# A change to a kernel

A Trainium2 kernel in raw Bass. Each change is traced through the code before it is run; then its result is given, and at the end why.

## The inputs

From the reference program:

~~~python
D_MODEL = 1024
BATCH = 1
SEQ = 512
DEPTH = 1
GRID_W = 64
CTX_LEN = 256
N_MIXERS = 2
N_CONV_LAYERS = (DEPTH + N_MIXERS - 1) // N_MIXERS
N_DELTA_LAYERS = DEPTH // N_MIXERS
CONV_WIDTH = 31
DN_HEADS = 8
DN_HEAD_DIM = D_MODEL // DN_HEADS
DN_SHORT_CONV = 5
DN_CHUNK = 64
N_DIRS = 2
DN_QKV = 3 * D_MODEL
DN_IN = 4 * D_MODEL + 2 * N_DIRS * DN_HEADS
FFN_HIDDEN = 4 * D_MODEL
EPS = 1e-6
DEPTH_2 = 2
N_DIFF_HEADS = 6
DIFF_HEAD_DIM = 64
DIFF_V_DIM = 2 * DIFF_HEAD_DIM
N_FOURIER_GROUPS = 4
FOURIER_GROUP_DIM = 64
ATTN_QK_W = N_DIFF_HEADS * 2 * DIFF_HEAD_DIM
ATTN_V_W = N_DIFF_HEADS * DIFF_V_DIM
FOURIER_W = N_FOURIER_GROUPS * FOURIER_GROUP_DIM
EVEN_IN_W = 2 * ATTN_QK_W + ATTN_V_W + FOURIER_W
EVEN_MIX_W = ATTN_V_W + FOURIER_W
CONV_K = 3
N_EXPERTS = 16
EC_CAPACITY_FACTOR = 2
D_EXPERT = 1024
ROPE_BASE = 10000.0
Q_BLOCK = 128
N_EVEN = (DEPTH_2 + 1) // 2
N_ODD = DEPTH_2 // 2
_drawn_inputs = setup_inputs
def setup_inputs(seed=0):
    out = dict(first_inputs(seed))
    for name, value in second_inputs(seed + 1).items():
        if name != "x":
            out[name + "_2"] = value
    return out
def setup_inputs(seed=0):
    import zlib
    import numpy as np
    out = dict(_drawn_inputs(seed))
    spreads = {}
    factors = {'norm1_g': 8.0,
     'norm2_g': 4.751,
     'conv_b_pw1': 8.0,
     'conv_b_dw': 6.403,
     'conv_ln_g': 8.0,
     'conv_ln_b': 8.0,
     'conv_b_pw2': 6.919,
     'norm_mix_2': 4.344,
     'norm_ffn_2': 5.709,
     'attn_q_norm_2': 8.0,
     'attn_k_norm_2': 8.0,
     'lam_q2_2': 3.125,
     'lam_k2_2': 2.686,
     'attn_subln_2': 8.0}
    for name, (base, spread) in spreads.items():
        noise = np.random.default_rng([zlib.crc32(name.encode()), seed]).standard_normal(out[name].shape)
        drawn = base * np.exp(spread * noise) if base else spread * noise
        out[name] = __import__('jax').numpy.asarray(drawn.astype(out[name].dtype))
    for name, factor in factors.items():
        out[name] = (out[name] * factor).astype(out[name].dtype)
    return out
~~~

## The kernel

This version passes the check below. Parts that the changes do not touch are left out, as marked.

~~~python
from contextlib import ExitStack
import numpy as np
import concourse.bass as bass
from concourse import mybir
F32 = mybir.dt.float32
ALU = mybir.AluOpType
ACT = mybir.ActivationFunctionType
AX = mybir.AxisListType
P = 128
D = 1024
DT = D // P
N = 512
NT = N // P
# ... lines 14 to 23 left out
QKW = HEADS * 2 * HD
E = 16
CAP = 2 * N // E
PAIRS = E // 2
# ... lines 28 to 47 left out
for _n, _w in (("ident", 128), ("ones_d", 128), ("ones_v", 128), ("ones_h", 128), ("rope", 128), ("dft_d", 256),
# ... lines 49 to 52 left out
def constants():
# ... lines 54 to 57 left out
    put("ident", np.eye(P))
# ... lines 59 to 80 left out
def block_kernel(nc, A, out):
# ... lines 82 to 87 left out
    def tiles(engines):
        t0 = len(tile_by)
        tile_by.extend(engines)
        return t0
    def add(src, release, slot=None):
        n = len(stream)
        stream.append((src, n % RING if slot is None else slot))
# ... lines 95 to 98 left out
    T_X = tiles(["dve"] * 8)
    T_V = tiles(["dve"] * 2)
    B_MOD = {0: add_mod(0)}
    T_PW1 = tiles(["act"] * 16)
# ... lines 103 to 111 left out
    T_PW2 = tiles(["act"] * 8)
    B_PW2 = [add(blk(A["conv_w_pw2"][0], 0, b * N), ("tile_done", T_PW2 + 4 * b + 4)) for b in range(2)]
    T_W1, T_W2, B_W1, B_W2 = {}, {}, {}, {}
    for half in range(2):
        T_W1[half] = tiles(["act"] * 16)
        T_W2[half] = tiles(["dve"] * 8)
# ... lines 118 to 122 left out
        for nh in range(2):
            for kq in range(2):
                B_W2[half].append(add(blk(A["mlp_w2"][0], half * 2048 + kq * D, nh * N),
                                      ("tile_done", T_W2[half] + 4 * nh + 4)))
    T_C = tiles(["dve"] * 8)
    B_IN = []
    units = []
    IN_ORDER = [[("q", i) for i in range(4)],
                [("q", 4), ("q", 5), ("k", 0), ("k", 1), ("c", 0), ("c", 1)],
                [("k", i) for i in range(2, 6)] + [("c", i) for i in range(2, 6)],
                [("v", i) for i in range(NT + CT)],
                [("w", i) for i in range(NT + CT)] + [("f", 0), ("f", 1)]]
    in_tiles = []
    for b, order in enumerate(IN_ORDER):
        for kind, i in order:
            t = tiles(["dve" if kind == "f" else "act"])
            in_tiles.append((b, kind, i, t))
            if kind in "qkc":
                units.append((kind, i, t))
        assert (len(stream) - 58) < 5 and len(stream) >= 58
        B_IN.append(add(blk(A["attn_w_in_2"][0], 0, b * N), ("tile_done", t + 1), 4 + b % 2))
    T_F1 = tiles(["dve"] * 4)
    T_F2 = tiles(["dve"] * 2)
    B_CS = add(blk(A["dft_n"], 0, 0), ("tile_done", T_F2 + 2), 5)
    T_WO = tiles(["dve"] * 8)
    B_WO = [add(blk(A["attn_w_out_2"][0], 0, b * N), ("tile_done", T_WO + 4 * b + 4), 4 + b) for b in range(2)]
    FIRST = len(stream)
# ... lines 150 to 161 stand in the diff
            T_O[j] = tiles(["act", "dve", "dve"])
    for half in range(2):
        last = T_O[4 * half + 3]
        for pos, part in enumerate((1, 2, 0)):
            order_o.append((part, half))
            add(blk(A["conv_w_in_2"][0], 0, part * D + half * N), ("tile_done", last + pos + 1))
    T_OO = tiles(["dve"] * 8)
    for b in range(2):
        add(blk(A["conv_w_out_2"][0], 0, b * N), ("tile_done", T_OO + 4 * b + 4))
    add_route(1)
    T_OUT = tiles(["dve"] * 8)
# ... lines 173 to 179 left out
    for n, (src, slot) in enumerate(stream):
# ... lines 181 to 189 left out
    tile_free = []
    for e in tile_by:
        count[e] += 1
        tile_free.append((e, count[e]))
    with ExitStack() as ctx:
        def sb(name, shape, dt=F32):
            return ctx.enter_context(nc.sbuf_tensor(name, shape, dt))
        S = {}
# ... lines 198 to 200 left out
        psum = ctx.enter_context(nc.psum_tensor("psum", [P, 8, 512], F32))
        STAT, MISC = 6, 7
        ring = sb("ring", [P, RING * BLK])
        xT = sb("xT", [P, DT, N])
        hT = sb("hT", [P, DT, N])
# ... lines 206 to 224 left out
        rw = sb("rw", [P, 2, DT, E])
        small = sb("small", [P, 32])
        logits = sb("logits", [P, NT, E])
        aff = sb("aff", [P, NT, E])
        pos = sb("pos", [P, NT, E])
        top8 = sb("top8", [E, 8])
# ... lines 231 to 233 left out
        ident, cos, sin = const("ident"), const("cos"), const("sin")
# ... lines 235 to 245 left out
        x_tok = hT[:, :, :].rearrange("p a b -> p (a b)").rearrange("p (t d) -> p t d", t=NT)
# ... lines 247 to 255 left out
        vtok = carve(ring, 2 * BLK, NT + CT, QKW)
# ... lines 257 to 261 left out
        dft1 = carve(arena, 4096, NT, 512)
# ... lines 263 to 271 left out
        h_tok = carve(arena, 0, NT, D)
        xsT = carve(arena, 4096, DT, P)
        sel = carve(arena, 5120, NT, 2, CAP)
        gsel = carve(arena, 5632, NT, 2, CAP)
# ... lines 276 to 280 left out
        lgT, affT, left = (carve(arena, 10752 + N * m, N)[0:E, :] for m in range(3))
        out_tok = carve(arena, 0, NT, D)
        landed = [sem(f"landed{i}") for i in range(RING)]
        for name in (
            "vec_in", "x_in", "ctx_in", "const_in", "small_in", "stored",
            "tile_done", "act_free", "dve_free", "act_link", "dve_link", "pool_link", "pads_zero",
            "tap_ready", "tap_added", "c_silu", "mod_row", "mod_row_sb", "mod_turned", "mod_raw_ready", "mod_ready",
            "sq_ready", "sq_used", "rms_ready", "scaled", "h_ready",
            "u_ready", "conv_done", "mean_done", "mean_sb", "centered",
            "x_pw2", "x_moe", "gains", "hid_ready", "lam_sum", "lam_exp", "qk_in",
# ... lines 291 to 293 left out
            "soft_exp", "aff_ready", "pos_ready", "acc_zero",
# ... lines 295 to 299 left out
        FREE = {"act": S["act_free"], "dve": S["dve_free"]}
        def emptied(t0):
            return lambda j: (FREE[tile_free[t0 + j][0]], tile_free[t0 + j][1])
# ... lines 303 to 310 left out
        NORM1, LN, NORM2, FINAL, CTXN, MIX0, FFN0, MIX1, FFN1 = range(9)
        BIASED = {NORM1: 0, LN: 1, NORM2: 2, CTXN: 3, MIX0: 4, FFN0: 5, MIX1: 6, FFN1: 7}
        block = ctx.enter_context(nc.Block())
        @block.sync
        def _(sp):
            def load(n):
                src, slot = stream[n]
# ... lines 318 to 320 left out
                sp.dma_start(slot_ap(slot), src).then_inc(landed[slot], 16)
            def load_experts(layer):
# ... lines 323 to 331 left out
                with sp.Fori(0, PAIRS) as i:
# ... lines 333 to 336 left out
                    for m, (w, half, name, value) in enumerate(plan):
                        sp.wait_ge(S[name], value)
                        for e in range(2):
                            slot = (s0 + 2 * m + e) % RING
                            src = w[bass.ds(2 * i + e, 1), :, :, half * N:(half + 1) * N]
                            sp.dma_start(slot_ap(slot), src.rearrange("e p k n -> p (e k) n"))\
# ... lines 343 to 349 left out
            for n in range(FIRST, SECOND):
                if prev_of[n] is not None and n < FIRST + RING:
                    sp.wait_ge(S["down_done"], 2 * PAIRS + 1)
                    src, slot = stream[n]
                    sp.dma_start(slot_ap(slot), src).then_inc(landed[slot], 16)
# ... lines 355 to 357 left out
            for t in range(NT):
                sp.wait_ge(*emptied(T_OUT)(2 * t + 1))
                sp.dma_start(out[0, t * P:(t + 1) * P, :], out_tok[:, t, :]).then_inc(S["stored"], 16)
            sp.wait_ge(S["stored"], 16 * NT)
        @block.gpsimd
        def _(pool):
# ... lines 364 to 373 left out
            def mod_bias(rnd):
                a, r = divmod(rnd, 3)
# ... lines 376 to 378 left out
                for m, v in enumerate(slots):
# ... lines 380 to 395 left out
            for m, j in enumerate(POOL_CONV):
# ... lines 397 to 406 left out
            mod_bias(2)
            made.append(len(made) + 1)
            pool.tensor_tensor(gain[:, 7, :], modv[:, 0, 16:24], vecT[:, COL["b_pw2"]:COL["b_pw2"] + 8], ALU.mult)\
                .then_inc(S["gains"], 1)
            make_gain(1, 0, 32, ("norm2_g", 0))
            for rnd in range(3, 9):
                mod_bias(rnd)
                if rnd == 5:
                    make_gain(2, 1, 8, ("mix_g", 0))
                    make_gain(3, 2, 8, ("mix_g", 0))
                    make_gain(4, 1, 32, ("ffn_g", 0))
# ... lines 418 to 424 stand in the diff
            S_ = S
            g0 = [("c", 0), ("c_2", 8), ("norm2_g", 32), ("norm1_g", 24), ("conv_b_pw1", 48), ("conv_b_dw", 64),
                  ("conv_ln_g", 72), ("conv_ln_b", 80), ("conv_b_pw2", 88)]
            n_vec = 0
            def rows(dst, src):
                nonlocal n_vec
                act.dma_start(dst, src).then_inc(S_["vec_in"], 16)
                n_vec += 1
            for name, at in g0:
                w = A[name].shape[1] // P
                rows(vec_rows[at:at + w, 0, :], A[name][0].rearrange("(r p) -> r p", p=P))
# ... lines 436 to 442 left out
            for m, name in enumerate(("attn_q_norm_2", "attn_k_norm_2")):
# ... lines 444 to 448 left out
            rows(vec_rows[48:128, 2, :], taps[0:80])
            rows(vec_rows[0:128, 3, :], taps[80:208])
            rows(vec_rows[0:40, 4, :], taps[208:248])
            assert n_vec == N_VEC
            for m, name in enumerate(("lam_q1_2", "lam_k1_2", "lam_q2_2", "lam_k2_2")):
                act.dma_start(lam_in[:, m, :], A[name][0].partition_broadcast(P)).then_inc(S_["small_in"], 16)
            for layer in range(2):
                act.dma_start(rw[:, layer, :, :], A["router_w_2"][layer].rearrange("(k p) e -> p k e", p=P))\
                    .then_inc(S_["small_in"], 16)
            link_n = [0]
            def link(ins):
                link_n[0] += 1
                ins.then_inc(S["act_link"], 1)
                act.wait_ge(S["act_link"], link_n[0])
            def squares(n, src, ready, width=N):
                for j in range(DT):
                    g = DT * n + j
                    act.wait_ge(*ready(j))
                    if g >= 2:
                        act.wait_ge(S["sq_used"], g - 1)
                    act.activation(sq[:, g % 2, 0:width], src[:, j, :], ACT.Square).then_inc(S["sq_ready"], 1)
            def root(n, width=N):
                act.wait_ge(S["sq_used"], DT * n + DT)
                if n:
                    act.wait_ge(S["scaled"], DT * n)
                act.activation(rms[:, 0:width], psum[:, STAT, 0:width], ACT.Sqrt, bias=eps[:, 0:1])\
                    .then_inc(S["rms_ready"], 1)
            def shift(n, dst, bias, func=ACT.Identity):
                for j in range(DT):
                    act.wait_ge(S["scaled"], DT * n + j + 1)
                    act.activation(dst[:, j, :], dst[:, j, :], func, bias=bias[:, j:j + 1]).then_inc(S["h_ready"], 1)
            def mod_row(rnd):
                act.wait_ge(S["mod_row"], rnd + 1)
                act.activation(mod_rows[:, :], psum[:, MISC, :], ACT.Copy).then_inc(S["mod_row_sb"], 1)
            def mod_turned(rnd):
# ... lines 484 to 486 left out
                for m, c in enumerate(picks):
                    act.activation(mod_raw[:, rnd, m, :].rearrange("p (q j) -> p q j", q=4), view[:, :, :, c], ACT.Copy)\
# ... lines 489 to 493 left out
            act.wait_ge(FREE["dve"], T_V + 2)
# ... lines 495 to 497 left out
            squares(NORM1, xT, emptied(T_X))
# ... lines 499 to 502 left out
            shift(NORM1, hT, modv[:, 0, 0:8])
            def pw1(j):
                for m, dst in enumerate((glu_s, glu_a)):
                    t = T_PW1 + 2 * j + m
                    act.wait_ge(S["tile_done"], t + 1)
# ... lines 508 to 510 left out
                    act.activation(dst[:, j % 2, :], psum[:, t % 6, :], ACT.Sigmoid if m == 0 else ACT.Identity,
                                   bias=vecT[:, col:col + 1]).then_inc(FREE["act"], 1)
# ... lines 513 to 516 left out
            for m, j in enumerate(POOL_CONV):
                for k in range(TAPS):
# ... lines 519 to 533 left out
                    else:
                        act.activation(dst, u, ACT.Copy, scale=w).then_inc(S["tap_ready"], 1)
            act.wait_ge(S["mean_done"], 1)
            act.activation(tmp[:, 0, :], psum[:, STAT, :], ACT.Copy).then_inc(S["mean_sb"], 1)
            squares(LN, cv, lambda j: (S["centered"], j + 1))
            root(LN)
            shift(LN, hT, vecT[:, COL["ln_b"]:COL["ln_b"] + 8], ACT.Silu)
            act.wait_ge(S["gains"], 2)
            for j in range(DT):
                t = T_PW2 + j
                act.wait_ge(S["tile_done"], t + 1)
                if j >= 2:
                    act.wait_ge(S["x_pw2"], j - 1)
                act.activation(tmp[:, j % 2, :], psum[:, t % 6, :], ACT.Identity, bias=gain[:, 7, j:j + 1],
                               scale=modv[:, 0, 16 + j:17 + j]).then_inc(FREE["act"], 1)
            squares(NORM2, xT, lambda j: (S["x_pw2"], j + 1))
            root(NORM2)
            shift(NORM2, hT, modv[:, 0, 24:32])
            act.dma_start(ctx_tok[:, :, :], A["ctx_2"][0].rearrange("(t p) d -> p t d", p=P))\
                .then_inc(S["ctx_in"], 16)
            for half in range(2):
                for m in range(16):
                    t = T_W1[half] + m
                    act.wait_ge(S["tile_done"], t + 1)
                    act.activation(hid[:, m, :], psum[:, t % 6, :], ACT.Relu).then_inc(FREE["act"], 1)
                    if m in (3, 7, 11):
                        mod_row(3 + 3 * half + m // 4)
                    if m in (4, 8, 12):
                        mod_turned(3 + 3 * half + m // 4 - 1)
            squares(FINAL, xT, emptied(T_W2[1]))
            root(FINAL)
            squares(CTXN, xcT, emptied(T_C), NC)
            root(CTXN, NC)
            shift(CTXN, hcT, modv[:, 2, 0:8])
            squares(MIX0, xT, lambda j: (S["scaled"], DT * FINAL + j + 1))
            root(MIX0)
            shift(MIX0, hT, modv[:, 1, 0:8])
            act.wait_ge(S["lam_sum"], 2)
            act.activation(lam[:, 2:4], lam[:, 0:2], ACT.Exp).then_inc(S["lam_exp"], 1)
            def unit_in(u):
                kind, i, t = units[u]
                w = NC if kind == "c" else N
                act.wait_ge(S["tile_done"], t + 1)
# ... lines 577 to 580 left out
                act.activation(qs[:, u % 4, 0:w], psum[:, t % 6, 0:w], ACT.Copy).then_inc(S["qk_in"], 1)
                act.activation(sq[:, u % 2, 0:w], psum[:, t % 6, 0:w], ACT.Square).then_inc(FREE["act"], 1)
# ... lines 583 to 589 left out
            for b, kind, i, t in in_tiles:
# ... lines 591 to 595 left out
                elif kind in "vw":
# ... lines 597 to 599 left out
                    act.wait_ge(S["tile_done"], t + 1)
                    if kind == "v":
                        dst, src = vtok[:, i, 0:N], psum[:, t % 6, :]
                    else:
                        dst, src = vtok[:, i, N:QKW], psum[:, t % 6, 0:QKW - N]
                    act.activation(dst, src, ACT.Copy).then_inc(FREE["act"], 1)
# ... lines 606 to 614 left out
            def turn_in(it):
# ... lines 616 to 619 left out
                act.activation(aT[:, 0:4, m * P:(m + 1) * P], psum[:, 6, :].rearrange("p (a b) -> p a b", a=4),
                               ACT.Copy).then_inc(S["aT_sb"], 1)
                act.activation(aT[:, 4:6, m * P:(m + 1) * P], psum[:, 7, 0:256].rearrange("p (a b) -> p a b", a=2),
                               ACT.Copy).then_inc(S["aT_sb"], 1)
            def head_out(h):
# ... lines 625 to 627 left out
                act.activation(o_sb, psum[:, 7, :], ACT.Copy).then_inc(S["o_in"], 1)
# ... lines 629 to 633 left out
            for it in range(4 * HEADS):
                if it + 1 < 4 * HEADS:
                    exps(it + 1)
                if it and it % 4 == 0:
                    head_out(it // 4 - 1)
                if it > 4 and it % 4 == 1:
                    head_root(it // 4 - 1)
                turn_in(it)
            head_out(HEADS - 1)
            head_root(HEADS - 1)
            squares(FFN0, xT, emptied(T_WO))
# ... lines 645 to 652 stand in the diff
                    act.wait_ge(S["gathered"], 2 * n + 1)
                    act.activation(xsT[:, 0:4, :], psum[:, 6, :].rearrange("p (a b) -> p a b", a=4), ACT.Copy)\
                        .then_inc(S["xs_act"], 1)
                    act.wait_ge(S["gate_done"], 2 * n + 1)
                    act.wait_ge(S["a_ready"], 2 * n + 1)
                    act.activation(sil[:, 0, :], psum[:, 0, :], ACT.Silu).then_inc(S["sil_ready"], 1)
                    act.wait_ge(S["gselT_done"], n + 2)
                    act.activation(gselT, psum[:, 6, :], ACT.Copy).then_inc(S["gselT_sb"], 1)
                    act.wait_ge(S["gate_done"], 2 * n + 2)
                    act.activation(sil[:, 1, :], psum[:, 1, :], ACT.Silu).then_inc(S["sil_ready"], 1)
                    act.wait_ge(S["aT_done"], 2 * n + 1)
                    act.activation(aeT[:, 0:4, :], psum[:, 6, :].rearrange("p (a b) -> p a b", a=4), ACT.Copy)\
                        .then_inc(S["aT_act"], 1)
                    act.wait_ge(S["down_done"], 2 * n + 2)
                    act.activation(y_sb[:, 0:N], psum[:, 4, :], ACT.Copy).then_inc(S["y_act"], 1)
            softmax(0)
            experts(0)
            squares(MIX1, xT, lambda j: (S["x_moe"], j + 1))
            root(MIX1)
            act.wait_ge(S["mod_ready"], 9)
            shift(MIX1, hT, modv[:, 3, 0:8])
            for j in range(DT):
                t = T_O[j]
                act.wait_ge(S["tile_done"], t + 1)
                if j >= 2:
                    act.wait_ge(*emptied(T_O[j - 2] + 1)(0))
                act.activation(cg[:, j % 2, :], psum[:, t % 6, :], ACT.Copy).then_inc(FREE["act"], 1)
            squares(FFN1, xT, emptied(T_OO))
            root(FFN1)
            shift(FFN1, hT, modv[:, 3, 24:32])
# ... lines 683 to 685 left out
        def _(pe):
            def begin(t):
                if t >= 6:
                    e, v = tile_free[t - 6]
                    pe.wait_ge(FREE[e], v)
                return psum[:, t % 6, :]
            def dense(t, w, col, src, kts, width=N, start=True, stop=True, ready=None):
                bank = psum[:, t % 6, :]
                for k in range(kts):
                    if ready is not None:
                        pe.wait_ge(*(ready(k) if callable(ready) else (S[ready[0]], ready[1] + k + 1)))
                    ins = pe.matmul(bank[:, 0:width], w[:, k, col:col + P], src(k), start=start and k == 0,
                                    stop=stop and k == kts - 1)
                return ins
            def turn_tile(t, parts, ready=None):
                bank = begin(t)
                if ready is not None:
                    pe.wait_ge(*ready)
                for m, (src, p) in enumerate(parts):
# ... lines 705 to 714 stand in the diff
                                    stop=j == DT - 1)
                    ins.then_inc(S["sq_used"], 1)
            def mod_gemv(rnd):
                ws = [arrived(pe, n) for n in B_MOD[rnd]]
                if rnd == 0:
                    pe.wait_ge(S["c_silu"], 1)
                else:
                    pe.wait_ge(S["mod_raw_ready"], rnd)
                for k in range(DT):
                    for q in range(4):
                        ins = pe.matmul(psum[32 * q:32 * q + 32, MISC, :], cpad[:, k, :], ws[q][:, k, :],
                                        start=k == 0, stop=k == DT - 1, skip_group_check=True)
                ins.then_inc(S["mod_row"], 1)
            def mod_turn(rnd):
                pe.wait_ge(S["mod_row_sb"], rnd + 1)
                for j in range(4):
                    ins = pe.transpose(psum[:, MISC, j * P:(j + 1) * P], mod_rows[:, j * P:(j + 1) * P], ident)
# ... lines 732 to 736 left out
            for j in range(DT):
                turn_tile(T_X + j, [(x_tok[:, t, j * P:(j + 1) * P], P) for t in range(NT)])
            pe.wait_ge(S["vec_in"], 16 * N_VEC)
            turn_tile(T_V, [(vec_rows[0:VEC_ROWS[g], g, :], VEC_ROWS[g]) for g in range(4)])
            turn_tile(T_V + 1, [(vec_rows[0:VEC_ROWS[4], 4, :], VEC_ROWS[4])])
            norm_stat(NORM1)
            mod_gemv(0)
            mod_turn(0)
            def pw1(j):
                ws = B_PW1[j // 4]
                for m in range(2):
                    t = T_PW1 + 2 * j + m
                    begin(t)
                    w = arrived(pe, ws[m])
                    dense(t, w, (j % 4) * P, lambda k: hT[:, k, :], DT,
                          ready=("h_ready", 0) if j == 0 and m == 0 else None).then_inc(S["tile_done"], 1)
# ... lines 753 to 760 left out
            pe.wait_ge(S["rms_ready"], 1)
            n_dve = n_pool = 0
            for m, j in enumerate(CONV_ORDER):
                if j in POOL_CONV:
                    n_pool += 1
                    pe.wait_ge(S["tap_added"], TAPS * n_pool)
                else:
                    n_dve += 1
                    pe.wait_ge(S["conv_done"], n_dve)
                ins = pe.matmul(psum[:, STAT, :], const("ones_d"), cv[:, j, :], start=m == 0, stop=m == DT - 1)
            ins.then_inc(S["mean_done"], 1)
            pe.wait_ge(S["mean_sb"], 1)
            norm_stat(LN)
            for j in range(DT):
                t = T_PW2 + j
                begin(t)
# ... lines 777 to 783 stand in the diff
                    begin(t)
                    w = arrived(pe, B_W1[half][m // 4])
                    dense(t, w, (m % 4) * P, lambda k: hT[:, k, :], DT,
                          ready=("h_ready", 16) if (half, m) == (0, 0) else None).then_inc(S["tile_done"], 1)
                    if m in (3, 7, 11):
                        mod_gemv(3 + 3 * half + m // 4)
                    if m in (4, 8, 12):
                        mod_turn(3 + 3 * half + m // 4 - 1)
                for nh in range(2):
                    for kq in range(2):
                        w = arrived(pe, B_W2[half][2 * nh + kq])
                        for j in range(4):
                            t = T_W2[half] + 4 * nh + j
                            if kq == 0:
                                begin(t)
                            ins = dense(t, w, j * P, lambda k: hid[:, 8 * kq + k, :], DT, start=kq == 0, stop=kq == 1,
# ... lines 800 to 809 stand in the diff
                w = NC if units[u][0] == "c" else N
                pe.wait_ge(FREE["act"], tile_free[units[u][2]][1])
                if u:
                    pe.wait_ge(S["qk_rms"], u)
                else:
                    pe.wait_ge(S["rms_ready"], MIX0 + 1)
                pe.matmul(psum[:, STAT, 0:w], const("ones_h"), sq[:, u % 2, 0:w], start=True, stop=True)\
                    .then_inc(S["qk_stat"], 1)
            rotated = [0]
            def unit_rotate(u):
                if units[u][0] == "c":
# ... lines 821 to 829 left out
            first = True
            for b, kind, i, t in in_tiles:
                begin(t)
                w = arrived(pe, B_IN[b])
                if kind in "qkf":
                    col = {"q": i * P, "k": QKW + i * P, "f": 2 * QKW + QKW + i * P}[kind] - b * N
                    ins = dense(t, w, col, lambda k: hT[:, k, :], DT, ready=("h_ready", 32) if first else None)
                    first = False
                elif kind == "c":
                    ins = dense(t, w, QKW + i * P - b * N, lambda k: hcT[:, k, :], DT, width=NC)
                else:
                    width = N if kind == "v" else QKW - N
                    for k in range(DT):
                        src = hT[:, k, i * P:(i + 1) * P] if i < NT else hcT[:, k, (i - NT) * P:(i - NT + 1) * P]
                        ins = pe.matmul(psum[:, t % 6, 0:width], src, w[:, k, 0:width], start=k == 0, stop=k == DT - 1)
                ins.then_inc(S["tile_done"], 1)
# ... lines 846 to 857 left out
            for t in range(NT):
                begin(T_F1 + t)
                pe.wait_ge(*emptied(in_tiles[-1][3])(0))
                for ft in range(2):
                    ins = pe.matmul(psum[:, (T_F1 + t) % 6, 256 * ft:256 * ft + 256], fT[:, ft, t * P:(t + 1) * P],
                                    const("dft_d"), start=ft == 0, stop=ft == 1, skip_group_check=True)
                ins.then_inc(S["tile_done"], 1)
            w = arrived(pe, B_CS)
            for ft in range(2):
                begin(T_F2 + ft)
                pe.wait_ge(*emptied(T_F1)(3))
                for m in range(2 * NT):
                    t, part = m % NT, m // NT
                    ins = pe.matmul(psum[:, (T_F2 + ft) % 6, :], dft1[:, t, 256 * ft + P * part:256 * ft + P * part + P],
                                    w[:, m, :], start=m == 0, stop=m == 2 * NT - 1)
                ins.then_inc(S["tile_done"], 1)
            for e in ("act", "dve"):
                pe.wait_ge(FREE[e], [v for x, v in tile_free[:T_F2 + 2] if x == e][-1])
            pe.wait_ge(S["qk_done"], len(units))
            def scores(it):
                h, m = divmod(it, 4)
# ... lines 879 to 881 left out
                for c, lo, hi, bank, at in ((0, N, NK, 1, 0), (1, 0, N, 2, 0), (0, 0, N, 0, 0), (1, N, NK, 1, 256)):
                    if at:
                        pe.wait_ge(S["score_half"], it + 1)
                    ins = pe.matmul(psum[:, banks + bank, at:at + hi - lo], qT[64 * c:64 * c + 64, h, m * P:(m + 1) * P],
                                    kT[64 * c:64 * c + 64, h, lo:hi], start=True, stop=True, skip_group_check=True)
                    if bank == 1:
                        ins.then_inc(S["scores" if at else "score_half"], 1)
            def attn_turn(it):
# ... lines 890 to 894 left out
                for k in range(6):
                    if k == 4 and it and it % 4 == 0:
                        pe.wait_ge(S["o_in"], 2 * (it // 4))
                    ins = pe.transpose(psum[:, 6 + k // 4, (k % 4) * P:(k % 4 + 1) * P],
                                       attn[:, it % 2, k * P:(k + 1) * P], ident)
# ... lines 900 to 919 left out
                    head_stat(it // 4 - 1)
                attn_turn(it)
            values(HEADS - 1)
            head_stat(HEADS - 1)
            for j in range(DT):
                t = T_WO + j
                if j == 0:
                    pe.wait_ge(S["aT_sb"], 8 * HEADS)
                    pe.wait_ge(S["o_rms"], HEADS)
                    pe.wait_ge(S["o_ready"], HEADS)
                else:
# ... lines 931 to 969 stand in the diff
                    n = i + PAIRS * layer
                    def pair(m):
                        got = []
                        for e in range(2):
                            slot = (s0 + 2 * m + e) % RING
                            before = MOE_LOADS[layer][slot]
                            pe.wait_ge(landed[slot], 32 * i + 16 * (before + (2 * m + e) // RING + 1))
                            got.append(slot_ap(slot))
                        return got
                    def products(bank, m, src, name):
                        wa, wb = pair(m)
                        for k in range(DT):
                            for e, w in enumerate((wa, wb)):
                                ins = pe.matmul(psum[64 * e:64 * e + 64, bank, :], src[:, k, 64 * e:64 * e + 64],
                                                w[:, k, :], start=k == 0, stop=k == DT - 1, skip_group_check=True)
# ... lines 985 to 987 left out
                    for fj in range(DT):
                        for tt in range(NT):
                            ins = pe.matmul(psum[:, 6 + fj // 4, (fj % 4) * P:(fj % 4 + 1) * P],
                                            h_tok[:, tt, fj * P:(fj + 1) * P],
                                            sel[:, tt, :, :].rearrange("p a b -> p (a b)"),
                                            start=tt == 0, stop=tt == NT - 1)
# ... lines 994 to 1000 left out
                    for tt in range(NT):
                        ins = pe.transpose(psum[:, 6, tt * P:(tt + 1) * P],
                                           gsel[:, tt, :, :].rearrange("p a b -> p (a b)"), ident)
# ... lines 1004 to 1008 left out
                    for half in range(2):
                        pe.wait_ge(S["a_ready"], 2 * n + 2 + half)
                        for j in range(4):
                            ins = pe.transpose(psum[:, 6 + half, j * P:(j + 1) * P],
                                               act_e[:, half, j * P:(j + 1) * P], ident)
# ... lines 1014 to 1030 left out
            norm_stat(MIX1)
            oo = FIRST
            def mixed_at(k):
                return emptied(T_O[k] + 2)(0)
            for j in range(DT):
                for m in range(3):
                    t = T_O[j] + m
                    begin(t)
                    w = arrived(pe, oo + 3 * (j // 4) + m)
                    dense(t, w, (j % 4) * P, lambda k: hT[:, k, :], DT,
                          ready=("h_ready", 8 * BIASED[MIX1]) if (j, m) == (0, 0) else None)\
                        .then_inc(S["tile_done"], 1)
            for j in range(DT):
                t = T_OO + j
                begin(t)
# ... lines 1046 to 1052 stand in the diff
                tt, half = divmod(m, 2)
                turn_tile(T_OUT + m, [(xT[:, 4 * half + j, tt * P:(tt + 1) * P], P) for j in range(4)],
                          ready=(S["x_moe"], 16))
        @block.vector
        def _(dve):
            link_n = [0]
            def link(ins):
                link_n[0] += 1
                ins.then_inc(S["dve_link"], 1)
                dve.wait_ge(S["dve_link"], link_n[0])
            def scale(n, src, dst, gains, width=N):
                if n:
                    dve.wait_ge(S["scaled"], DT * n)
                dve.wait_ge(S["rms_ready"], n + 1)
                link(dve.reciprocal(rstd[:, 0:width], rms[:, 0:width]))
                for j in range(DT):
                    ins = dve.scalar_tensor_tensor(out=dst[:, j, :], in0=src[:, j, :], scalar=gains[:, j:j + 1],
                                                   in1=rstd[:, 0:width], op0=ALU.mult, op1=ALU.mult)
# ... lines 1071 to 1073 left out
            def add_to_x(t, g, j):
                dve.wait_ge(S["tile_done"], t + 1)
                dve.scalar_tensor_tensor(out=xT[:, j, :], in0=psum[:, t % 6, :], scalar=g[:, j:j + 1],
                                         in1=xT[:, j, :], op0=ALU.mult, op1=ALU.add).then_inc(FREE["dve"], 1)
            for name in ("a_ready", "y_dve", "acc_added"):
                dve.sem_inc(S[name], 1)
            for j in range(DT):
                dve.wait_ge(S["tile_done"], T_X + j + 1)
                dve.tensor_copy(xT[:, j, :], psum[:, (T_X + j) % 6, :]).then_inc(FREE["dve"], 1)
            dve.wait_ge(S["tile_done"], T_V + 1)
# ... lines 1084 to 1088 left out
            ins.then_inc(FREE["dve"], 1)
            dve.wait_ge(S["tile_done"], T_V + 2)
            dve.tensor_copy(vecT[:, 4 * P:4 * P + VEC_ROWS[4]], psum[:, (T_V + 1) % 6, 0:VEC_ROWS[4]])\
                .then_inc(FREE["dve"], 1)
            dve.wait_ge(FREE["dve"], T_V + 2)
# ... lines 1094 to 1103 left out
            scale(NORM1, xT, hT, gain[:, 0, :])
            def glu(j):
                dve.wait_ge(*emptied(T_PW1 + 2 * j)(1))
# ... lines 1107 to 1139 left out
            scale(LN, cv, hT, vec("ln_g"))
            for j in range(DT):
                dve.wait_ge(FREE["act"], tile_free[T_PW2 + j][1])
                dve.tensor_tensor(xT[:, j, :], xT[:, j, :], tmp[:, j % 2, :], ALU.add).then_inc(S["x_pw2"], 1)
            dve.wait_ge(S["gains"], 3)
            scale(NORM2, xT, hT, gain[:, 1, :])
            for half in range(2):
                for m in range(16):
                    dve.wait_ge(FREE["act"], tile_free[T_W1[half] + m][1])
# ... lines 1149 to 1151 left out
            for j in range(DT):
                t = T_C + j
                dve.wait_ge(S["tile_done"], t + 1)
                dve.tensor_copy(xcT[:, j, :], psum[:, t % 6, 0:NC]).then_inc(FREE["dve"], 1)
            scale(FINAL, xT, xT, vec("final_g"))
            dve.wait_ge(FREE["dve"], tile_free[T_C + 7][1])
            dve.wait_ge(S["gains"], 8)
            scale(CTXN, xcT, hcT, gain[:, 3, :], NC)
            scale(MIX0, xT, hT, gain[:, 2, :])
# ... lines 1161 to 1192 left out
            for b, kind, i, t in in_tiles:
                if kind == "f":
                    dve.wait_ge(S["tile_done"], t + 1)
                    dve.tensor_copy(fT[:, i, :], psum[:, t % 6, :]).then_inc(FREE["dve"], 1)
            for t in range(NT):
                dve.wait_ge(S["tile_done"], T_F1 + t + 1)
                dve.tensor_copy(dft1[:, t, :], psum[:, (T_F1 + t) % 6, :]).then_inc(FREE["dve"], 1)
            for ft in range(2):
                dve.wait_ge(S["tile_done"], T_F2 + ft + 1)
                dve.tensor_copy(hT[:, HEADS + ft, :], psum[:, (T_F2 + ft) % 6, :]).then_inc(FREE["dve"], 1)
# ... lines 1203 to 1227 left out
            def head_norm(h):
                dve.wait_ge(S["o_rms"], h + 1)
                link(dve.reciprocal(rstd[:, :], rms[:, :]))
                dve.scalar_tensor_tensor(out=hT[:, h, :], in0=o_sb, scalar=gqk[:, 2:3], in1=rstd[:, :], op0=ALU.mult,
                                         op1=ALU.mult).then_inc(S["o_ready"], 1)
                dve.wait_ge(S["o_ready"], h + 1)
            softmax_max(0)
            for it in range(4 * HEADS):
                if it + 1 < 4 * HEADS:
                    softmax_max(it + 1)
                combine(it)
                if it > 4 and it % 4 == 1:
                    head_norm(it // 4 - 1)
            head_norm(HEADS - 1)
            for j in range(DT):
# ... lines 1243 to 1262 stand in the diff
                link(dve.tensor_reduce(small[:, 20:24], aff[:, :, :], AX.X, ALU.add))
# ... lines 1264 to 1272 stand in the diff
                link(dve.tensor_scalar(affT[:, :], left[:, :], 0.0, None, ALU.is_lt))
# ... lines 1274 to 1283 stand in the diff
                def each(src, i):
                    return src[:, :, bass.ds(2 * i, 2)].unsqueeze(3).to_broadcast([P, NT, 2, CAP])
                with dve.Fori(0, PAIRS) as i:
                    n = i + PAIRS * layer
                    dve.wait_ge(S["gselT_done"], n + 1)
                    dve.tensor_tensor(sel, iota, each(pos, i), ALU.is_equal).then_inc(S["sel_ready"], 1)
                    dve.wait_ge(S["sel_ready"], n + 1)
                    dve.tensor_tensor(gsel, sel, each(aff, i), ALU.mult).then_inc(S["gsel_ready"], 1)
                    dve.wait_ge(S["gathered"], 2 * n + 2)
                    dve.tensor_copy(xsT[:, 4:8, :], psum[:, 7, :].rearrange("p (a b) -> p a b", a=4))\
                        .then_inc(S["xs_dve"], 1)
# ... lines 1295 to 1304 left out
                    for fj in range(DT):
                        dve.wait_ge(S["scattered"], 8 * n + fj + 1)
                        dve.tensor_tensor(hT[:, fj, :], hT[:, fj, :], psum[:, 6 + fj % 2, :], ALU.add)\
# ... lines 1308 to 1310 left out
                for j in range(DT):
                    dve.scalar_tensor_tensor(out=xT[:, j, :], in0=hT[:, j, :], scalar=modv[:, v, 40 + j:41 + j],
                                             in1=xT[:, j, :], op0=ALU.mult, op1=ALU.add).then_inc(S["x_moe"], 1)
# ... lines 1314 to 1316 left out
            scale(MIX1, xT, hT, gain[:, 5, :])
            dve.memset(zpad[:, 0:1], 0.0)
            link(dve.memset(zpad[:, N + 1:N + 2], 0.0))
            for j in range(DT):
                t = T_O[j]
                dve.wait_ge(S["tile_done"], t + 2)
                dve.wait_ge(FREE["act"], tile_free[t][1])
                dve.tensor_tensor(zpad[:, 1:N + 1], psum[:, (t + 1) % 6, :], cg[:, j % 2, :], ALU.mult)\
                    .then_inc(FREE["dve"], 1)
                dve.wait_ge(FREE["dve"], tile_free[t + 1][1])
# ... lines 1327 to 1333 left out
                dve.wait_ge(S["tile_done"], t + 3)
                dve.tensor_tensor(mixed[:, j, :], psum[:, (t + 2) % 6, :], zc, ALU.mult).then_inc(FREE["dve"], 1)
            for j in range(DT):
                add_to_x(T_OO + j, modv[:, 3, 16:24], j)
            scale(FFN1, xT, hT, gain[:, 6, :])
            route_all(1)
            experts(1)
            for m in range(8):
                tt, half = divmod(m, 2)
                t = T_OUT + m
                dve.wait_ge(S["tile_done"], t + 1)
                dve.tensor_copy(out_tok[:, tt, half * N:(half + 1) * N], psum[:, t % 6, :]).then_inc(FREE["dve"], 1)
# ... lines 1346 to 1365 left out
~~~

## The check

Each version is built for the chip and then run in the instruction-level simulator with its race detector on. The run must end, and the outputs must be finite and agree with the reference within bounds. A version can fail by a data race, a semaphore race, a deadlock, NaN or inf, wrong values, a read of memory that it has not written, or a refusal by the build. The simulator fills memory that was never written with NaN and refuses most reads of bytes that still belong to an earlier tile.

## Change 1, to the kernel above

~~~diff
--- before.py
+++ after.py
@@ -150,12 +150,14 @@
     assert FIRST % RING == 0
     T_O = {}
     order_o = []
-    T_R, T_H = {}, {}
+    T_LOG, T_H, T_AFF, T_POS = {}, {}, {}, {}
     def add_route(layer):
-        logits_t = tiles(["dve"])
-        T_H[layer] = tiles(["dve"] * 8)
-        turns = tiles(["dve"] * 3)
-        T_R[layer] = [logits_t, turns, turns + 1, turns + 2]
+        T_LOG[layer] = tiles(["dve"])
+        first = tiles(["act"] * 4)
+        T_AFF[layer] = tiles(["dve"])
+        then = tiles(["act"] * 4)
+        T_H[layer] = [first + m for m in range(4)] + [then + m for m in range(4)]
+        T_POS[layer] = tiles(["dve"])
     add_route(0)
     for half in range(2):
         for j in range(4 * half, 4 * half + 4):
@@ -418,7 +420,7 @@
             make_gain(5, 3, 8, ("mix_g", 8))
             make_gain(6, 3, 32, ("ffn_g", 8))
             for layer in range(2):
-                pool.wait_ge(*emptied(T_H[layer])(7))
+                pool.wait_ge(*emptied(T_H[layer][7])(0))
                 pool.memset(hT[:, :, :], 0.0).then_inc(S["acc_zero"], 1)
         @block.scalar
         def _(act):
@@ -645,8 +647,13 @@
             root(FFN0)
             shift(FFN0, hT, modv[:, 1, 24:32])
             def softmax(layer):
-                act.wait_ge(*emptied(T_R[layer][1])(0))
+                act.wait_ge(*emptied(T_LOG[layer])(0))
                 act.activation(aff[:, :, :], logits[:, :, :], ACT.Exp).then_inc(S["soft_exp"], 1)
+                for m, t in enumerate(T_H[layer]):
+                    tt, half = divmod(m, 2)
+                    act.wait_ge(S["tile_done"], t + 1)
+                    act.activation(h_tok[:, tt, half * N:(half + 1) * N], psum[:, t % 6, :], ACT.Copy)\
+                        .then_inc(FREE["act"], 1)
             def experts(layer):
                 with act.Fori(0, PAIRS) as i:
                     n = i + PAIRS * layer
@@ -705,10 +712,10 @@
                     w = src.shape[-1]
                     ins = pe.transpose(bank[0:w, m * P:m * P + p], src, ident[0:p, 0:p])
                 ins.then_inc(S["tile_done"], 1)
-            def norm_stat(n, width=N):
-                if n:
-                    pe.wait_ge(S["rms_ready"], n)
-                for j in range(DT):
+            def norm_stat(n, width=N, js=range(DT)):
+                for j in js:
+                    if n and j == 0:
+                        pe.wait_ge(S["rms_ready"], n)
                     g = DT * n + j
                     pe.wait_ge(S["sq_ready"], g + 1)
                     ins = pe.matmul(psum[:, STAT, 0:width], const("ones_d"), sq[:, g % 2, 0:width], start=j == 0,
@@ -777,7 +784,8 @@
                 w = arrived(pe, B_PW2[j // 4])
                 dense(t, w, (j % 4) * P, lambda k: hT[:, k, :], DT,
                       ready=("h_ready", 8) if j == 0 else None).then_inc(S["tile_done"], 1)
-            norm_stat(NORM2)
+                norm_stat(NORM2, js=[j - 1] if j else [])
+            norm_stat(NORM2, js=[DT - 1])
             for half in range(2):
                 for m in range(16):
                     t = T_W1[half] + m
@@ -800,10 +808,11 @@
                                         ready=("hid_ready", 16 * half + 8 * kq) if nh == 0 and j == 0 else None)
                             if kq == 1:
                                 ins.then_inc(S["tile_done"], 1)
+                                norm_stat(FINAL, js=[4 * nh + j - 1] if half == 1 and nh + j else [])
+            norm_stat(FINAL, js=[DT - 1])
             pe.wait_ge(S["ctx_in"], 16)
             for j in range(DT):
                 turn_tile(T_C + j, [(ctx_tok[:, t, j * P:(j + 1) * P], P) for t in range(CT)])
-            norm_stat(FINAL)
             norm_stat(CTXN, NC)
             norm_stat(MIX0)
             def unit_stat(u):
@@ -931,39 +940,33 @@
                     begin(t)
                 w = arrived(pe, B_WO[j // 4])
                 dense(t, w, (j % 4) * P, lambda k: hT[:, k, :], DT).then_inc(S["tile_done"], 1)
-            norm_stat(FFN0)
+                norm_stat(FFN0, js=[j - 1] if j else [])
+            norm_stat(FFN0, js=[DT - 1])
             def route(layer):
                 n = FFN0 if layer == 0 else FFN1
-                t = T_R[layer][0]
+                t = T_LOG[layer]
                 begin(t)
                 for k in range(DT):
                     pe.wait_ge(S["h_ready"], 8 * BIASED[n] + k + 1)
-                    ins = pe.matmul(psum[0:E, t % 6, :], rw[:, layer, k, :], hT[:, k, :], start=k == 0, stop=k == DT - 1)
+                    for tt in range(NT):
+                        ins = pe.matmul(psum[:, t % 6, tt * E:(tt + 1) * E], hT[:, k, tt * P:(tt + 1) * P],
+                                        rw[:, layer, k, :], start=k == 0, stop=k == DT - 1, skip_group_check=True)
                 ins.then_inc(S["tile_done"], 1)
                 for m in range(8):
+                    if m == 4:
+                        turn_tile(T_AFF[layer], [(aff[:, tt, :], P) for tt in range(NT)],
+                                  ready=(S["aff_ready"], layer + 1))
                     tt, half = divmod(m, 2)
-                    turn_tile(T_H[layer] + m, [(hT[:, 4 * half + j, tt * P:(tt + 1) * P], P) for j in range(4)])
-                t = T_R[layer][1] - 1
-                pe.wait_ge(FREE["dve"], tile_free[T_R[layer][0]][1])
-                begin(t + 1)
+                    turn_tile(T_H[layer][m], [(hT[:, 4 * half + j, tt * P:(tt + 1) * P], P) for j in range(4)])
+                pe.wait_ge(S["pos_ready"], layer + 1)
+                begin(T_POS[layer])
                 for m in range(NT):
-                    ins = pe.transpose(psum[:, (t + 1) % 6, m * E:(m + 1) * E], lgT[:, m * P:(m + 1) * P],
-                                       ident[0:E, 0:E])
-                ins.then_inc(S["tile_done"], 1)
-                pe.wait_ge(S["aff_ready"], layer + 1)
-                begin(t + 2)
-                for m in range(NT):
-                    ins = pe.transpose(psum[0:E, (t + 2) % 6, m * P:(m + 1) * P], aff[:, m, :], ident)
-                ins.then_inc(S["tile_done"], 1)
-                pe.wait_ge(S["pos_ready"], layer + 1)
-                begin(t + 3)
-                for m in range(NT):
-                    ins = pe.transpose(psum[:, (t + 3) % 6, m * E:(m + 1) * E], left[:, m * P:(m + 1) * P],
+                    ins = pe.transpose(psum[:, T_POS[layer] % 6, m * E:(m + 1) * E], left[:, m * P:(m + 1) * P],
                                        ident[0:E, 0:E])
                 ins.then_inc(S["tile_done"], 1)
             def experts(layer):
                 s0 = 0 if layer == 0 else SECOND % RING
-                t = T_R[layer][3]
+                t = T_POS[layer]
                 for e in ("act", "dve"):
                     pe.wait_ge(FREE[e], [v for x, v in tile_free[:t + 1] if x == e][-1])
                 with pe.Fori(0, PAIRS) as i:
@@ -1046,7 +1049,8 @@
                 w = arrived(pe, oo + 6 + j // 4)
                 dense(t, w, (j % 4) * P, lambda k: mixed[:, k, :], DT,
                       ready=mixed_at if j == 0 else None).then_inc(S["tile_done"], 1)
-            norm_stat(FFN1)
+                norm_stat(FFN1, js=[j - 1] if j else [])
+            norm_stat(FFN1, js=[DT - 1])
             route(1)
             experts(1)
             for m in range(8):
@@ -1243,20 +1247,12 @@
                 add_to_x(T_WO + j, modv[:, 1, 16:24], j)
             scale(FFN0, xT, hT, gain[:, 4, :])
             def route_all(layer):
-                t = T_R[layer][1] - 1
                 lt = logits[:, :, :]
                 def wide(ap):
                     return ap.unsqueeze(2).to_broadcast([P, NT, E])
-                t0 = T_R[layer][0]
-                dve.wait_ge(S["tile_done"], t0 + 1)
-                dve.tensor_copy(lgT[:, :], psum[0:E, t0 % 6, :]).then_inc(FREE["dve"], 1)
-                for m in range(8):
-                    tt, half = divmod(m, 2)
-                    dve.wait_ge(S["tile_done"], T_H[layer] + m + 1)
-                    dve.tensor_copy(h_tok[:, tt, half * N:(half + 1) * N], psum[:, (T_H[layer] + m) % 6, :])\
-                        .then_inc(FREE["dve"], 1)
-                dve.wait_ge(S["tile_done"], t + 2)
-                ps = psum[:, (t + 1) % 6, 0:NT * E].rearrange("p (a b) -> p a b", a=NT)
+                t = T_LOG[layer]
+                dve.wait_ge(S["tile_done"], t + 1)
+                ps = psum[:, t % 6, 0:NT * E].rearrange("p (a b) -> p a b", a=NT)
                 link(dve.tensor_reduce(small[:, 16:20], ps, AX.X, ALU.max))
                 dve.tensor_tensor(lt, ps, wide(small[:, 16:20]), ALU.subtract).then_inc(FREE["dve"], 1)
                 dve.wait_ge(S["soft_exp"], layer + 1)
@@ -1264,9 +1260,10 @@
                 link(dve.reciprocal(small[:, 24:28], small[:, 20:24]))
                 dve.tensor_tensor(aff[:, :, :], aff[:, :, :], wide(small[:, 24:28]), ALU.mult)\
                     .then_inc(S["aff_ready"], 1)
-                dve.wait_ge(S["tile_done"], t + 3)
-                dve.tensor_copy(left[:, :], psum[0:E, (t + 2) % 6, :]).then_inc(FREE["dve"], 1)
-                dve.wait_ge(FREE["dve"], tile_free[t + 2][1])
+                t = T_AFF[layer]
+                dve.wait_ge(S["tile_done"], t + 1)
+                dve.tensor_copy(left[:, :], psum[0:E, t % 6, :]).then_inc(FREE["dve"], 1)
+                dve.wait_ge(*emptied(t)(0))
                 for r in range(CAP // 8):
                     link(dve.max(top8[:, :], left[:, :]))
                     link(dve.match_replace(left[:, :], top8[:, :], left[:, :], -1.0))
@@ -1274,10 +1271,11 @@
                 link(dve.tensor_tensor_scan(lgT[:, :], one[0:E, :].to_broadcast([E, N]), affT[:, :], 0.0, ALU.mult,
                                             ALU.add))
                 dve.tensor_tensor(left[:, :], lgT[:, :], affT[:, :], ALU.mult).then_inc(S["pos_ready"], 1)
-                dve.wait_ge(S["tile_done"], t + 4)
-                dve.tensor_copy(pos[:, :, :], psum[:, (t + 3) % 6, 0:NT * E].rearrange("p (a b) -> p a b", a=NT))\
+                t = T_POS[layer]
+                dve.wait_ge(S["tile_done"], t + 1)
+                dve.tensor_copy(pos[:, :, :], psum[:, t % 6, 0:NT * E].rearrange("p (a b) -> p a b", a=NT))\
                     .then_inc(FREE["dve"], 1)
-                dve.wait_ge(FREE["dve"], tile_free[t + 3][1])
+                dve.wait_ge(*emptied(t)(0))
                 dve.wait_ge(S["acc_zero"], layer + 1)
             def experts(layer):
                 iota = const("iota").unsqueeze(1).unsqueeze(1).to_broadcast([P, NT, 2, CAP])
~~~

### Trace

1. Hunks in order.
 - Tile tables: `T_R` becomes `T_LOG`, `T_AFF`, `T_POS`. `T_H[layer]` becomes a list of eight tiles, now freed by act. Eleven tiles per layer replace twelve.
 - Pool: the memset of `hT` waits on `emptied(T_H[layer][7])(0)`.
 - Scalar `softmax`: waits on `T_LOG`, runs Exp, then makes eight copies into `h_tok`, counted on `act_free`.
 - `norm_stat`: gains `js`; the `rms_ready` wait is made only at j == 0. Bank 6 (STAT), `sq_ready`, `sq_used`.
 - PE, PW2 loop: `norm_stat(NORM2, js=[j - 1])` inside the loop, the last one after it.
 - PE, W2 loop: the same for FINAL; the later full call is removed.
 - PE, WO loop: the same for FFN0. `route`: logits as four column groups of one bank, with tokens on partitions; aff turned in the middle of the `T_H` tiles; the `lgT` turn removed.
 - PE, OO loop: the same for FFN1.
 - Vector `route_all`: reads logits directly from PSUM; the copies to `lgT` and `h_tok` are removed; tile names renewed.

2. Tile order. With `T_LOG` = t0, the list is first = t0+1..t0+4 (act), `T_AFF` = t0+5 (dve), then = t0+6..t0+9 (act), `T_POS` = t0+10 (dve). PE issues `T_LOG`, `T_H[0..3]`, `T_AFF` at m == 4, `T_H[4..7]`, `T_POS`: the same order, so `tile_done` counts fit. Dve frees t0, t0+5, t0+10 in program order, and act frees its eight in order. `begin(t0+6)` needs t0 freed by the dve subtraction, which comes before Exp. `begin(t0+10)` needs t0+4, freed by act's fourth copy.

3. Does the route chain close a cycle? PE stops at `T_AFF` on `aff_ready`, which dve gives after `soft_exp`. Act gives `soft_exp` before its copies, needing only `emptied(T_LOG)`. Dve needs only `tile_done` of `T_LOG`, which PE has already posted. No cycle here.

4. Pool memset. `emptied(T_H[layer][7])(0)` gives (act_free, count of t0+9). Act's copy of t0+9 waited for its `tile_done`, and PE matmuls complete in program order by the Trainium skill's TensorE page, so the PE reads of `hT` for the logits and all eight turns are finished. `dve.wait_ge(S["acc_zero"], layer + 1)` still stands before the expert sums.

5. `norm_stat` for NORM2, question: when can PE meet its wait inside the PW2 loop? NORM2 = 2, so g = 16 + j. For loop index j = 0 the list is empty. For j = 1 the call is `js=[0]`:
 - `pe.wait_ge(S["rms_ready"], 2)`, given by `root(LN)`, the second root. This precedes PW2's input, so it is met.
 - `pe.wait_ge(S["sq_ready"], g + 1)`, that is 17.

 Increments of `sq_ready` come from `squares`: NORM1 gives 8 and LN gives 8, total 16. The 17th must be the first of `squares(NORM2, ...)`.

6. Where does act issue that one? The scalar lines read `for j in range(DT): t = T_PW2 + j; act.wait_ge(S["tile_done"], t + 1)`, then the activation into `tmp`, and only after the loop `squares(NORM2, xT, lambda j: (S["x_pw2"], j + 1))`. No hunk touches that loop. Trips on act:
 - j = 0: waits `tile_done` >= T_PW2+1; PE has posted it.
 - j = 1: waits T_PW2+2; PE posted it with dense j = 1, just before its stat call.
 - j = 2: waits T_PW2+3, plus `x_pw2` >= 1.

 `tile_done` reaches T_PW2+3 only from dense at PE's j = 2. PE stands at j = 1 waiting for `sq_ready` 17.

7. Could anything else lift it? The stat call has the same indentation as `dense(...)`, so it is in the loop body; the line after the loop is `norm_stat(NORM2, js=[DT - 1])`. The PE stream is one program and its wait holds all later instructions, so dense 2 is not issued. Act's stream likewise cannot pass its wait at j = 2 to reach `squares`. Dve can do `x_pw2` for j = 0 and 1 and then waits for `FREE["act"]` of tile T_PW2+2. Pool supplies gains only. The cycle is PE (sq_ready 17) → act (tile_done T_PW2+3) → PE. It depends on no timing. Lines left out near there could matter by posting extra `sq_ready`; but the count in `squares` and `norm_stat` is exact by g, and `squares` for LN ends at 16.

8. FINAL: act's W1 loop for half 1 ends before `squares(FINAL, xT, emptied(T_W2[1]))`, and those W1 tiles precede W2 on PE. At nh = 0, j = 1 PE waits for 33 − 8 = 25 = 8·3+1, which follows dve's `add_to_x` of tile 0, already posted. No cycle. The index 4·nh+j−1 runs 0..6, and 7 follows the loop.

9. FFN0 and FFN1: `squares(FFN0, xT, emptied(T_WO))` and `squares(FFN1, xT, emptied(T_OO))` need only earlier tiles of the same loop, and act has no tile waits in between. So these interleavings are live; NORM2 alone has act as the consumer of every tile in its loop.

10. Logit groups. For k = 0 the four matmuls of tt = 0..3 all carry `start=True` into columns 0–15, 16–31, 32–47, 48–63 of one bank, on all 128 partitions. The Trainium skill's PSUM page says a first matmul clears the written bits over the whole 2 KiB bank in its quadrants. After k = 0 only columns 48–63 keep set bits. At k = 1, tt = 0, 1 and 2 find clear bits and overwrite, losing the k = 0 product; from k = 2 on they add. Three quarters of the tokens would get logits without 128 of their 1024 features. `skip_group_check=True` quiets a check but not the bits. This would be wrong values, were the run to reach it.

11. New operands. Logits: lhsT `hT[:, k, 128 columns]`, rhs `rw[:, layer, k, :]` 16 columns, output 128 × 16 fp32 in one bank, legal. `aff[:, tt, :]` turned gives `bank[0:16, ...]`, matching `psum[0:E, t % 6, :]`. Act reads PSUM and writes SBUF fp32. `lgT` is now first written by the scan before the multiply reads it.

12. Ranking. The logit fault is certain in values, but lies in `route(0)`, long after PW2. The PE–act cycle at the second PW2 tile is met first on every schedule, so no output is formed. The forecast is a hang: PE waiting for `sq_ready` 17 and act for the third PW2 tile.

Verdict before the run: it deadlocks (chance of passing: 2 in 100).

### Result

The version deadlocked.

~~~text
DeadlockException: Deadlock detected!
simulate(): machine quiescent with 17 timeline(s) still parked — deadlock:
  Core 0: PE waits for ACT, ACT waits for PE.
  The program has branches, so an instruction said to be still to come may never run.
  Core 0: PE is stuck at I-2351 (Matmult, kernel.py:721): sq_ready (Sem127) is 16 and must be >= 17. ACT I-1063 (Activation, kernel.py:471) would add 1, but comes 13 instruction
~~~

## Trying a fix

Steps 5 to 7 found it: PE's Matmult at kernel.py:721 needs `sq_ready` 17 and sees 16; ACT's I-1063 (kernel.py:471) would add it. The message is cut after "13 instruction". ACT must issue NORM2 squares inside its PW2 loop; step 10's clearing `start` flags also need mending.

~~~diff
--- before.py
+++ after.py
@@ -463,6 +463,6 @@
                 ins.then_inc(S["act_link"], 1)
                 act.wait_ge(S["act_link"], link_n[0])
-            def squares(n, src, ready, width=N):
-                for j in range(DT):
+            def squares(n, src, ready, width=N, js=range(DT)):
+                for j in js:
                     g = DT * n + j
                     act.wait_ge(*ready(j))
@@ -549,5 +549,6 @@
                 act.activation(tmp[:, j % 2, :], psum[:, t % 6, :], ACT.Identity, bias=gain[:, 7, j:j + 1],
                                scale=modv[:, 0, 16 + j:17 + j]).then_inc(FREE["act"], 1)
-            squares(NORM2, xT, lambda j: (S["x_pw2"], j + 1))
+                squares(NORM2, xT, lambda k: (S["x_pw2"], k + 1), js=[j - 1] if j else [])
+            squares(NORM2, xT, lambda k: (S["x_pw2"], k + 1), js=[DT - 1])
             root(NORM2)
             shift(NORM2, hT, modv[:, 0, 24:32])
@@ -951,5 +952,6 @@
                     for tt in range(NT):
                         ins = pe.matmul(psum[:, t % 6, tt * E:(tt + 1) * E], hT[:, k, tt * P:(tt + 1) * P],
-                                        rw[:, layer, k, :], start=k == 0, stop=k == DT - 1, skip_group_check=True)
+                                        rw[:, layer, k, :], start=k == 0 and tt == 0,
+                                        stop=k == DT - 1 and tt == NT - 1, skip_group_check=True)
                 ins.then_inc(S["tile_done"], 1)
                 for m in range(8):
~~~

At trip j, ACT needs only tile j, already posted, and `x_pw2` of j before squaring column j - 1; PE then passes `sq_ready` 16 + j. `sq_used` is at least 15 when the first square asks for it, and later squares stay within two buffers. One logit `start` clears the bank, so the other groups overwrite and then add, as in the `dft_d` tiles. Left-out aliases of buffers or a later race hidden by the hang remain the risk. Chance of passing: 88 in 100.

The patched version passed the check.

The pass confirms that the patch cures the hang, and its lines keep every interleaving on PE; the logit hunk was not run alone, and the patched version was not run on a chip. The cause's "must" holds only if the interleaving stays. "needs only tile j" is too strong by itself: from j = 1 on, the square also waits for `sq_used` >= 14 + j, which the try's next sentence takes up. "then add, as in the `dft_d` tiles" is wrong: each half there gets one matmul and adds nothing.

## Why change 1 failed

Each engine's stream stops at its wait. PE waited after its second PW2 tile for the first NORM2 square, and ACT had placed that square behind its waits for all eight tiles. Whatever feeds a consumer inside a producing loop must be reachable without waiting for a tile that the producer issues only after that consumer. In the original kernel the full `norm_stat(NORM2)` stood after the loop, so all eight tiles were posted first. A chip would hang too (not run); the Trainium skill's page on hangs names unsatisfiable semaphore waits as a usual cause.

The trace in hindsight. The forecast was right. Steps 5 to 7 decided it.

A false clause: step 7's "Pool supplies gains only". Pool also runs `mod_bias` and, by `tap_added`, part of the convolution; none of it is shown posting `sq_ready`, so the finding holds. Step 7 also allowed for lines left out; the count in the message settles that.

Step 10's logit fault was not reached by the failing run. The patched version lacks it: `start=k == 0 and tt == 0` clears the bank's bits once, and the other three groups overwrite first and then add.

To carry over. When one engine's per-tile consumer is moved into a producing loop, check that the engine feeding that consumer can reach its part without waiting for a later tile of the loop. If that engine also drains the tiles, its part must come before its wait for any tile that is issued only after the consumer. If it does not, and reaches its part without waiting for a later tile of the loop, as with FINAL, FFN0 and FFN1 here, its part may stay where it is.
